# A change to a kernel

A Trainium2 kernel in Tile. Each change is traced through the code before it is run; then its result is given, and at the end why.

## The inputs

From the reference program:

~~~python
D_MODEL = 1024
BATCH = 1
SEQ = 256
DEPTH = 2
CHUNK = 64
N_A_LAYERS = max(1, DEPTH // 2)
N_B_LAYERS = DEPTH - N_A_LAYERS
GLA_HEADS = 4
GLA_DK = D_MODEL // 2 // GLA_HEADS
GLA_DV = D_MODEL // GLA_HEADS
GLA_GATE_RANK = 16
GLA_GATE_TAU = 16.0
GLA_HK = GLA_HEADS * GLA_DK
GLA_HV = GLA_HEADS * GLA_DV
GLA_IN = 2 * GLA_HK + 2 * GLA_HV + GLA_GATE_RANK
DIFF_HEADS = 8
DIFF_DH = D_MODEL // (2 * DIFF_HEADS)
DIFF_DV = 2 * DIFF_DH
DIFF_QK = DIFF_HEADS * DIFF_DH
Q_BLOCK = 128
REL_BUCKETS = 32
REL_MAX_DIST = 128
MOE_GROUPS = 4
MOE_EXPERTS_PER_GROUP = 4
MOE_EXPERTS = MOE_GROUPS * MOE_EXPERTS_PER_GROUP
MOE_TOPK = 2
MOE_FF = D_MODEL // 2
DEEPNORM_ALPHA = (2.0 * DEPTH) ** 0.25
DEEPNORM_BETA = (8.0 * DEPTH) ** -0.25
LN_EPS = 1e-5
NEG_INF = -1e30
D_CONV = 256
CONV_GROUPS = 4
CONV_WIDTH = 3
D_GMLP = 256
GMLP_HEADS = 4
GMLP_HEAD_DIM = D_GMLP // GMLP_HEADS
GMLP_CHUNK = 128
HEAD_DIM = 64
NSA_HEADS = 8
NSA_KV_HEADS = 2
NSA_GROUP = NSA_HEADS // NSA_KV_HEADS
def setup_inputs(seed=0):
    out = dict(first_inputs(seed))
    for name, value in second_inputs(seed + 1).items():
        if name != "x":
            out[name + "_2"] = value
    return out
def setup_inputs(seed=0):
    import zlib
    import numpy as np
    out = dict(_drawn_inputs(seed))
    spreads = {}
    factors = {'b_lam_k1': 8.0, 'b_lam_q2': 8.0, 'b_g_sub': 3.939, 'ck_b1_2': 2.935}
    for name, (base, spread) in spreads.items():
        noise = np.random.default_rng([zlib.crc32(name.encode()), seed]).standard_normal(out[name].shape)
        drawn = base * np.exp(spread * noise) if base else spread * noise
        out[name] = jnp.asarray(drawn.astype(out[name].dtype))
    for name, factor in factors.items():
        out[name] = (out[name] * factor).astype(out[name].dtype)
    return out
~~~

## The kernel

This version passes the check below. Parts that the changes do not touch are left out, as marked.

~~~python
import math
from contextlib import ExitStack
import concourse.bass as bass
import concourse.tile as tile
from concourse import mybir
from concourse.masks import make_identity
from concourse._compat import with_exitstack
F32 = mybir.dt.float32
F32R = mybir.dt.float32r
BF16 = mybir.dt.bfloat16
I32 = mybir.dt.int32
AF = mybir.ActivationFunctionType
# ... lines 13 to 16 left out
P = 128
T = 256
D = 1024
NK = D // P
# ... lines 21 to 37 left out
def block_kernel(ctx: ExitStack, tc: tile.TileContext, A: dict, out: bass.AP, stop=None, cap=CAP):
    nc = tc.nc
    V, S, G, PE = nc.vector, nc.scalar, nc.gpsimd, nc.tensor
    def pool(stack, **kw):
        return stack.enter_context(tc.tile_pool(**kw))
    def phase_pool(stack, name, bufs=1):
        return pool(stack, name=name, bufs=bufs, reuse_waits="tile")
    const = pool(ctx, name="const", bufs=1)
    stream = pool(ctx, name="stream", bufs=1)
    base = pool(ctx, name="base", bufs=1)
    tiny = pool(ctx, name="tiny", bufs=2)
    psum = pool(ctx, name="psum", bufs=2, space=PSUM)
    dram = pool(ctx, name="dram", bufs=1, space=DRAM)
    uid = [0]
    def nm(s):
        uid[0] += 1
        return f"{s}_{uid[0]}"
    def ps(tag):
        return psum.tile([P, 512], F32, tag=tag, name=nm(tag), bufs=4 if tag == "acc" else 2)
    next_unit = [0]
    behind = []
    def unit(sub=V):
# ... lines 60 to 63 left out
        else:
            r = stream.tile([P, UNIT], F32, tag="raw", name=f"raw{u}", bufs=RAW)
            nc.sync.dma_start(r, A["wts"][u])
        hi = stream.tile([P, UNIT], F32R, tag="hi", name=f"hi{u}", bufs=HL)
        lo = stream.tile([P, UNIT], F32R, tag="lo", name=f"lo{u}", bufs=HL)
        for c in range(2):
            s = slice(c * UNIT // 2, (c + 1) * UNIT // 2)
            for ins in split(hi[:, s], lo[:, s], r[:, s], sub):
                queue_behind(ins)
        return hi, lo
    def queue_behind(ins):
        for b in behind:
            if b.ins.engine == ins.ins.engine:
                tc.add_manual_dep(ins.ins, b.ins.name,
                                  mybir.DependencyInfo(mybir.DependencyClass.NoSync, mybir.DependencyReason.DATA),
                                  reason="issue order")
    def mm3(o, lh, ll, rh, rl, start, stop):
        PE.matmul(o, lh, rh, start=start, stop=False)
        PE.matmul(o, lh, rl, start=False, stop=False)
        return PE.matmul(o, ll, rh, start=False, stop=stop)
    def split(hi, lo, src, sub=V):
        return [S.copy(hi, src), sub.tensor_tensor(lo, src, hi, op=ALU.subtract)]
    def row_bcast(eng, dst, src, offset, n):
        eng.dma_start(dst, bass.AP(tensor=src.tensor, offset=src.offset + offset, ap=[[0, dst.shape[0]], [1, n]]))
    x32 = base.tile([P, NK, T], F32, tag="x32", name="x32_0")
    first = stream.tile([P, UNIT], F32, tag="raw", name="raw0", bufs=RAW)
    for q in range(2):
        nc.sync.dma_start(x32[:, q * 4:q * 4 + 4, :], A["xT"][:, q * 4:q * 4 + 4, :])
        nc.sync.dma_start(first[:, q * 1024:q * 1024 + 1024], A["wts"][0][:, q * 1024:q * 1024 + 1024])
    ident = const.tile([P, P], F32, name="ident")
    make_identity(nc, ident)
    io = const.tile([P, P], F32, name="io")
    G.iota(io, pattern=[[1, P]], base=1, channel_multiplier=0, allow_small_or_imprecise_dtypes=True)
# ... lines 97 to 104 left out
    V.tensor_scalar(upper, jp, 0.0, None, op0=ALU.is_gt)
# ... lines 106 to 108 left out
    V.tensor_scalar(lower64, jp, 0.0, None, op0=ALU.is_lt)
# ... lines 110 to 115 left out
    V.tensor_scalar(mask_ge, jp, 0.0, None, op0=ALU.is_ge)
# ... lines 117 to 124 left out
    V.tensor_scalar(cmp_neg, cmp_end, 0.0, NEG, op0=ALU.is_gt, op1=ALU.mult)
    cmp_01 = const.tile([P, 2, 15], F32, name="cmp_01")
    V.tensor_scalar(cmp_01, cmp_end, 0.0, None, op0=ALU.is_le)
    halves_of = const.tile([P, 2, 31], F32, name="halves_of")
    for i in range(2):
        V.tensor_tensor(halves_of[:, i, :], ident[:, i * 64:i * 64 + 31], ident[:, i * 64 + 32:i * 64 + 63], op=ALU.add)
    base_e = const.tile([P, 4], F32, name="base_e")
    G.memset(base_e, math.e)
    def load_router(layer):
        rw = const.tile([P, NK, 20], F32, tag="route_w", name=nm("route_w"))
        rb = const.tile([P, 20], F32, tag="route_b", name=nm("route_b"))
        tc.keep_in_program_order(S.dma_start(rw, A["route_w"][layer]))
        row_bcast(S, rb, A["route_b"], layer * 20, 20)
        return rw, rb
    def rsqrt(dst, var, n):
        t = tiny.tile([P, 4], F32, tag="rs", name=nm("rs"), bufs=4)
        V.tensor_scalar(t[:, :n], var, EPS, None, op0=ALU.add)
        G.tensor_tensor(dst, t[:, :n], mhalf[:, :n], op=ALU.pow)
    def neg_scores(out, neg_max, p, bias):
        V.tensor_tensor_reduce(out, p, bias, scale=-1.0, scalar=3e38, op0=ALU.add, op1=ALU.min, accum_out=neg_max)
    ax = base.tile([P, 2, D], F32, name="ax")
    def new_pair():
        return (base.tile([P, NK, T], F32R, tag="xh", name=nm("xh")),
                base.tile([P, NK, T], F32R, tag="xl", name=nm("xl")))
    ln_idx = [0]
    def load_gb():
        i = ln_idx[0]
        ln_idx[0] += 1
        gb = base.tile([P, 2, D], F32, tag="gb", name=nm("gb"))
# ... lines 154 to 160 stand in the diff
            if tb:
                with tc.issue_after(self.last.ins):
                    return self._high(tb)
            return self._high(tb)
        def _high(self, tb):
            with tc.high_priority(200):
                return self._rows(tb)
        def _rows(self, tb):
            r, accs = ax[:, tb, :], self.accs[tb]
            halves = [slice(h * 512, (h + 1) * 512) for h in range(2)]
            sums = tiny.tile([P, 2], F32, tag="lns", name=nm("lns"))
            sq = tiny.tile([P, 1], F32, tag="lnq", name=nm("lnq"))
            mean = tiny.tile([P, 1], F32, tag="lnm", name=nm("lnm"))
# ... lines 174 to 182 stand in the diff
            with first:
                for h, sl in enumerate(halves):
                    V.scalar_tensor_tensor(accs[h], r[:, sl], mean, self.gb[:, 0, sl], op0=ALU.add, op1=ALU.mult)
            V.tensor_scalar(var, sq, 1.0 / D, EPS, op0=ALU.mult, op1=ALU.add)
            self.alone = [square, G.tensor_tensor(rs, var, mhalf[:, :1], op=ALU.pow)]
            with second:
                for h, sl in enumerate(halves):
                    self.last = V.scalar_tensor_tensor(r[:, sl], accs[h], rs, self.gb[:, 1, sl],
                                                       op0=ALU.mult, op1=ALU.add)
            return r
        def transposed(self, tb, r, put):
            for q in range(2):
                pt = ps("acc")
                for i in range(4):
                    k = q * 4 + i
                    PE.transpose(pt[:, i * P:(i + 1) * P], r[:, k * P:(k + 1) * P], ident)
                last = put((slice(None), slice(q * 4, q * 4 + 4), slice(tb * P, tb * P + P)),
                    pt.rearrange("p (a b) -> p a b", a=4))
            return last
    def ln_to_T(ln):
        pair = new_pair()
        def step(tb, second=None):
            r = ln.rows(tb)
            if second:
                behind[:] = ln.alone[1:]
                second()
            with tc.high_priority(200):
                behind[:] = ln.transposed(tb, r, lambda sl, p: split(pair[0][sl], pair[1][sl], p))
# ... lines 211 to 217 left out
    def mm_B(o, x, u, cb):
        wh, wl = u
        for k in range(NK):
            s = slice(k * 256 + cb * P, k * 256 + cb * P + P)
            mm3(o[:, :T], wh[:, s], wl[:, s], x[0][:, k, :], x[1][:, k, :], k == 0, k == NK - 1)
    def mm_A(o, x, u, tb, half=None, late=False):
        wh, wl = u
        ts_ = slice(tb * P, tb * P + P)
        n = 256 if half is None else 512
        blocks = [(kk, kk + (4 * half if half else 0)) for kk in range(UNIT // n)]
# ... lines 228 to 230 left out
        for i, ((kk, k), (part, w)) in enumerate(terms):
            last = PE.matmul(o[:, :n], x[part][:, k, ts_], w[:, kk * n:kk * n + n],
                             start=i == 0 and blocks[0][1] == 0,
                             stop=i == len(terms) - 1 and blocks[-1][1] == NK - 1)
        return last
    def out_proj(y, us, tb, accs, first=0, start=True, stop=True):
        ts_ = slice(tb * P, tb * P + P)
        for n, (wh, wl) in enumerate(us):
            order = [(kb, h, p) for kb in range(2) for h in range(2) for p in ((0, wh), (0, wl), (1, wh))]
            if n == 0:
                order.sort(key=lambda o: o[2][0])
            if n == len(us) - 1:
                order.sort(key=lambda o: o[1])
            for i, (kb, h, (part, w)) in enumerate(order):
                k = first + n * 2 + kb
                s = slice(kb * 1024 + h * 512, kb * 1024 + h * 512 + 512)
                PE.matmul(accs[h], y[part][:, k, ts_], w[:, s],
                          start=start and n == 0 and not any(o[1] == h for o in order[:i]),
                          stop=stop and n == len(us) - 1 and not any(o[1] == h for o in order[i + 1:]))
    def rows_to_T(r, y, tb, k0, nk, tags):
        for q in range(0, nk, 4):
            n = min(4, nk - q)
            pt = ps(tags[(q // 4) % len(tags)])
            for i in range(n):
                PE.transpose(pt[:, i * P:(i + 1) * P], r[:, (q + i) * P:(q + i + 1) * P], ident)
            sl = (slice(None), slice(k0 + q, k0 + q + n), slice(tb * P, tb * P + P))
            last = split(y[0][sl], y[1][sl], pt[:, :n * P].rearrange("p (a b) -> p a b", a=n))
        return last
    def gla():
        with ExitStack() as st:
# ... lines 261 to 263 left out
            for q in range(4):
                sl = (slice(None), slice(q * 2, q * 2 + 2), slice(None))
                split(x[0][sl], x[1][sl], x32[sl])
            wlr = c.tile([P, NK, 16], F32, name="wlr")
            S.dma_start(wlr, A["gla_lr"])
            wg2 = c.tile([33, 512], F32, name="wg2")
            V.memset(wg2, 0.0)
            S.dma_start(wg2[0:16, :], A["a_w_gate2"][0])
            S.dma_start(wg2[32:33, :], A["a_b_gate"])
# ... lines 273 to 275 left out
            pk = [ps("acc"), ps("acc")]
            for half in range(2):
                for tb in range(2):
                    mm_A(pk[tb], x, us[half], tb, half)
            pl = ps("ma")
            for k in range(NK):
                PE.matmul(pl[:16, :T], wlr[:, k, :], x32[:, k, :], start=k == 0, stop=k == NK - 1)
            S.copy(lrT[0:16, :], pl[:16, :T])
            v = [c.tile([P, D], F32, tag=f"v{tb}", name=f"v{tb}") for tb in range(2)]
            def values(h):
                us = [unit(), unit()]
                po = [ps("ma"), ps("mb")]
                for half in range(2):
                    for tb in range(2):
                        mm_A(po[tb], x, us[half], tb, half)
# ... lines 291 to 294 left out
            y = c.tile([P, 2, D], F32, name="y")
            zs = y[:, 0, :].rearrange("p (a b) -> p a b", a=2)
            t = y[:, 1, :].rearrange("p (a b) -> p a b", a=2)
            for tb in range(2):
                z = ps("acc")
# ... lines 300 to 303 left out
            S.activation(t, t, AF.Exp, scale=-1.0)
# ... lines 305 to 307 left out
            for tb in range(2):
                after = ps("acc")
                PE.matmul(after, lower64, la[:, tb, :], start=True, stop=True)
                S.activation(kd[:, tb, :], after, AF.Exp, scale=1.0 / 16.0)
                V.tensor_tensor(kd[:, tb, :], pk[tb], kd[:, tb, :], op=ALU.mult)
            dec = c.tile([P, 4, 4], F32, name="dec")
            pd = ps("acc")
# ... lines 315 to 318 left out
            S.activation(dec.rearrange("p a b -> p (a b)"), pd[:, :16], AF.Exp, scale=1.0 / 16.0)
# ... lines 320 to 322 left out
            for i in range(2):
                u = unit()
                for cb in range(2):
                    o = ps(("ma", "mb")[cb])
# ... lines 327 to 329 left out
            tc.keep_in_program_order(S.dma_start(ax, A["x"].rearrange("o (t p) d -> p (o t) d", p=P)))
# ... lines 331 to 334 left out
            gb = load_gb()
            sg = c.tile([P, 2, D], F32, name="sg")
# ... lines 337 to 339 left out
            def norm(tb):
                ss = tiny.tile([P, 4], F32, tag="ss", name=nm("ss"))
                rs = tiny.tile([P, 4], F32, tag="rs4", name=nm("rs4"))
                for h in range(4):
                    sl = slice((h % 2) * 256, (h % 2) * 256 + 256)
                    S.activation(y[:, tb, h * 256:(h + 1) * 256], po[tb][h // 2][:, sl], AF.Square, scale=1.0 / 16.0,
                                 accum_out=ss[:, h:h + 1])
                rsqrt(rs, ss, 4)
                V.tensor_tensor(sg[:, tb, :], sg[:, tb, :], gn, op=ALU.mult)
                for h in range(4):
                    sl = slice((h % 2) * 256, (h % 2) * 256 + 256)
# ... lines 351 to 354 left out
            def new_keys(tb):
                for hp in range(2):
                    pkv = [ps(("ma", "mb")[hp]) for _ in range(2)]
                    added[tb, hp] = pkv
                    for i in range(2):
                        h = hp * 2 + i
                        for half in range(2):
                            pt = slice(half * 64, half * 64 + 64)
                            last = PE.matmul(pkv[half][:, i * 256:(i + 1) * 256], kd[pt, tb, h * P:(h + 1) * P],
                                             v[tb][pt, h * 256:(h + 1) * 256], start=True, stop=True)
                return last
            def gate(ch, hf):
                tb, half = divmod(ch, 2)
                if hf == 0:
                    gates[ch] = ps("acc")
                last = mm_A(gates[ch], x, ur[half * 2 + hf], tb, hf)
                if hf == 1:
                    S.activation(sg[:, tb, half * 512:(half + 1) * 512], gates[ch], AF.Silu)
                return last
            def read(ch):
                tb, half = divmod(ch, 2)
                pt = slice(half * 64, half * 64 + 64)
                if half == 0:
                    po[tb] = [ps("acc"), ps("acc")]
                cur = w.tile([P, 4, 256], F32, tag="state", name=nm("state"))
                for hp in range(2):
                    pkv = added[tb, hp][half]
                    if ch == 0:
                        V.tensor_copy(cur[:, hp * 2:hp * 2 + 2, :].rearrange("p a b -> p (a b)"), pkv)
                    else:
                        for i in range(2):
                            h = hp * 2 + i
                            V.scalar_tensor_tensor(cur[:, h, :], state[0][:, h, :], dec[:, h, ch:ch + 1],
                                                   pkv[:, i * 256:(i + 1) * 256], op0=ALU.mult, op1=ALU.add)
                for h in range(4):
                    last = PE.matmul(po[tb][h // 2][pt, (h % 2) * 256:(h % 2) * 256 + 256],
                                     qT[:, h, ch * 64:(ch + 1) * 64], cur[:, h, :], start=True, stop=True)
                state[0] = cur
                return last
            gates, yTs = {}, []
            def turn(tb):
                yT = [c.tile([P, NK, P], F32R, tag=t, name=nm("yT")) for t in (f"v{tb}", ("la", "kd")[tb])]
                yTs.append(yT)
                behind[:] = rows_to_T(y[:, tb, :], yT, 0, 0, NK, ("ma", "mb"))
# ... lines 399 to 402 left out
            last = None
            for piece, *args in pieces:
                with (tc.issue_after(last.ins) if last else ExitStack()):
                    ins = piece(*args)
                last = ins or last
            us += [unit(), unit()]
            accs = []
            for tb in range(2):
                if tb:
                    turn(1)
                accs.append([ps("acc"), ps("acc")])
                out_proj(yTs[tb], us, 0, accs[tb])
            return LN(gb, accs), scratch, router
    def moe(layer, ln, wr, rb):
        XX = new_pair()
        xT = base.tile([P, NK, T], F32, tag="x32", name=nm("x32"))
        Xr = [[t[:, tb * 4:(tb + 1) * 4, :].rearrange("p a b -> p (a b)") for tb in range(2)] for t in XX]
        with ExitStack() as st:
            c = phase_pool(st, f"moe{layer}")
            w = phase_pool(st, f"moew{layer}", 2)
            sel_iota = io
            if cap != P:
                sel_iota = c.tile([P, P], F32, name="sel_iota")
                V.tensor_copy(sel_iota, io)
                V.memset(sel_iota[:, cap:], -1.0)
            oh = c.tile([P, 2, 4], F32, name="oh")
            posp = c.tile([P, 2, 4], F32, name="posp")
# ... lines 430 to 432 left out
            cnti = c.tile([P, 1], I32, name="cnti")
            def first_max(eq, val, mx):
                m = tiny.tile([P, 1], F32, tag="fm", name=nm("fm"))
                V.tensor_scalar(eq, val, mx, None, op0=ALU.is_equal)
                V.tensor_tensor(eq, eq, rev, op=ALU.mult)
                V.reduce_max(m, eq, axis=AX)
                return V.tensor_scalar(eq, eq, m, None, op0=ALU.is_equal)
            routed, chosen = {}, []
            def logits(tb):
                pl = ps("ma")
                for k in range(NK):
                    PE.matmul(pl[:, :20], xT[:, k, tb * P:(tb + 1) * P], wr[:, k, :], start=k == 0, stop=k == NK - 1)
                return pl
            def route(tb, pl):
                lg = c.tile([P, 20], F32, name=nm("lg"))
                V.tensor_tensor(lg, pl[:, :20], rb, op=ALU.add)
# ... lines 449 to 451 left out
                pp = ps("ma")
                for t in range(tb + 1):
                    PE.matmul(pp[:, 0:4], upper if t == tb else ones, oh[:, t, :], start=t == 0, stop=t == tb)
                V.scalar_tensor_tensor(posp[:, tb, :], pp[:, 0:4], 1.0, oh[:, tb, :], op0=ALU.add, op1=ALU.mult)
                routed[tb] = (lg, gmax)
            def slots(tb, g):
                return V.tensor_scalar(Pm[:, tb, g, :], sel_iota, posp[:, tb, g:g + 1], None, op0=ALU.is_equal)
            def weigh(tb):
# ... lines 460 to 481 left out
                V.scalar_tensor_tensor(pr2, oh1, -2.0, pr, op0=ALU.mult, op1=ALU.add)
                V.reduce_max(m2, pr2, axis=AX)
                first_max(oh2, pr2, m2)
                V.tensor_tensor(oh1, oh1, oh2, op=ALU.add)
                V.tensor_tensor(m1, m1, m2, op=ALU.add)
# ... lines 487 to 492 left out
            def group_weights(Pg, g, tag, bank="acc"):
                p = ps(bank)
                for tb in range(2):
                    PE.matmul(p[:, 0:4], Pg(tb).bitcast(F32), comb[:, tb, g, :], start=tb == 0, stop=tb == 1)
                cs = w.tile([P, 4], F32, tag="cs" + tag, name=nm("cs"))
                V.tensor_copy(cs, p[:, 0:4])
                return cs
            def group_PT(Pg, tag, bank="acc"):
                p = ps(bank)
                for tb in range(2):
                    PE.transpose(p[:, tb * P:(tb + 1) * P], Pg(tb).bitcast(F32), ident)
                PT = w.tile([P, T], F32R, tag="PT" + tag, name=nm("PT"))
                S.copy(PT, p[:, :T])
                return PT
            def gather(Pg, rows, banks=("acc", "acc")):
                p = [ps(banks[h]) for h in range(2)]
                for h in range(2):
                    sl = slice(h * 512, (h + 1) * 512)
                    for tb in range(2):
                        for i in range(2):
                            PE.matmul(p[h], Pg(tb), Xr[i][tb][:, sl], start=tb + i == 0, stop=tb + i == 2)
                    (S.copy if h == 0 else V.tensor_copy)(rows[:, sl], p[h])
            def gathered_T(rows, put, banks=("acc", "acc")):
                for h in range(2):
                    pt = ps(banks[h])
                    for j in range(4):
# ... lines 519 to 542 stand in the diff
                        sl = slice(h * 512, (h + 1) * 512)
                        V.tensor_tensor(ax[:, tb, sl], ax[:, tb, sl], res[tb][h], op=ALU.add)
            def hidden_T(h):
                p = ps("acc")
                for i in range(4):
                    PE.transpose(p[:, i * P:(i + 1) * P], h[:, i * P:(i + 1) * P], ident)
                return hidden_parts(p)
            def hidden_parts(p):
                hh = w.tile([P, 4, P], F32R, tag="hh", name=nm("hh"))
                hl = w.tile([P, 4, P], F32R, tag="hl", name=nm("hl"))
# ... lines 553 to 562 stand in the diff
                        order.sort(key=lambda o: o[1])
                    for fb, half in order:
                        f = n * 2 + fb
                        s = slice(fb * 1024 + half * 512, fb * 1024 + half * 512 + 512)
                        mm3(ycur[0][half], hh[:, f, :], hl[:, f, :], dh[:, s], dl[:, s],
                            e % 4 == 0 and f == 0, e % 4 == 3 and f == 3)
                if e % 4 == 3 and PT is not None:
                    add(scatter(PT, *y_parts(ycur[0], *y_tile())))
            middle = []
            def GU(xg, tag, us=None):
                o = ps(tag)
                for half in range(2):
                    wh, wl = us[half] if us else unit()
                    terms = [(kk, p) for kk in range(4) for p in ((0, wh), (0, wl), (1, wh))]
                    if us:
                        terms.sort(key=lambda t: t[1][0])
                    for i, (kk, (part, weights)) in enumerate(terms):
                        last = PE.matmul(o, xg[part][:, half * 4 + kk, :], weights[:, kk * 512:kk * 512 + 512],
                                  start=half == 0 and i == 0, stop=half == 1 and i == len(terms) - 1)
                    middle[half:] = [last]
                return o
            def prepare(g):
                Pg = lambda tb: Pm[:, tb, g, :]
                if g:
                    for tb in range(2):
                        slots(tb, g)
                rows = base.tile([P, D], F32, tag="x32", name=nm("xrow"))
                gather(Pg, rows)
                return rows, Pg
            gathered = []
            def prepared(rows, Pg):
                res = [w.tile([P, NK, P], F32R, tag=f"xg{i}", name=nm("xg")) for i in range(2)]
                def put(ks, p):
                    gathered[:] = split(res[0][:, ks, :], res[1][:, ks, :], p)
                gathered_T(rows, put)
                return res, Pg
            u0 = [unit(G)]
            lgs = []
            def parts(tb, sub, *ahead):
                behind[:] = ahead
                for ins in split(Xr[0][tb], Xr[1][tb], ax[:, tb, :], sub):
                    queue_behind(ins)
            for tb in range(2):
                with tc.high_priority(200):
                    r = ln.rows(tb)
                    if tb:
                        parts(0, G, *ln.alone)
                    act = ln.transposed(tb, r, lambda sl, p: S.copy(xT[sl], p))
                    if tb:
                        with tc.issue_after(ln.last.ins):
                            route(0, lgs[0])
                            slots(0, 0)
                        behind[:] = chosen
                        u0.append(unit())
                    lgs.append(logits(tb))
            parts(1, G, act)
            with tc.high_priority(200):
                route(1, lgs[1])
                slot = slots(1, 0)
            behind[:] = [act, slot]
# ... lines 623 to 628 stand in the diff
                if e % 4 == 0:
                    xg, Pg = nxt
                pg_ = GU(xg, "ma", None if e else u0)
                with tc.issue_after(middle[0].ins):
                    if e == 0:
                        for tb in range(2):
                            weigh(tb)
                            queue_behind(S.mul(ax[:, tb, :], ax[:, tb, :], ALPHA))
                        pc = ps("acc")
                        for tb in range(2):
                            PE.matmul(pc[:, 0:4], ones, oh[:, tb, :], start=tb == 0, stop=tb == 1)
                        V.reduce_max(cnt, pc[:, 0:4], axis=AX)
                        V.tensor_copy(cnti, cnt)
                    if e % 4 == 0:
                        cs = group_weights(Pg, g, "")
                        PT = group_PT(Pg, "")
                if pend:
                    hT = hidden_T(pend[1])
                sgt = w.tile([P, 512], F32, tag="sg", name=nm("sg"))
                S.activation(sgt, pg_, AF.Silu)
                if e % 4 == 3 and g < 3:
                    nxt = prepare(g + 1)
                pu_ = GU(xg, "mb")
                h = w.tile([P, 512], F32, tag="h", name=nm("h"))
# ... lines 653 to 710 stand in the diff
        c = base.tile([32, 2048], F32, tag="gb", name="relb")
        tab, oneh, rows = c[:, 0:8], c[:, 512:896], c[0:8, 1024:1408]
        tc.keep_in_program_order(S.dma_start(tab, A["rel_table"]))
        S.dma_start(oneh, A["buckets"])
        p = ps("acc")
        PE.matmul(p[0:8, :384], tab, oneh, start=True, stop=True)
        S.copy(rows, p[0:8, :384])
        S.dma_start(once, rows)
        S.dma_start(scratch, bass.AP(tensor=once.tensor, offset=once.offset, ap=[[0, P], [384, 8], [1, 384]]))
        return scratch
    def diff(scratch, ln):
        x, ln_step = ln_to_T(ln)
        with ExitStack() as st:
            c = phase_pool(st, "diff")
            w = phase_pool(st, "diffw", 2)
            Tb = c.tile([P, 8, 256], F32, name="Tb")
            ks = [c.tile([P, 2, 2, T], F32, tag=f"ks{hq}", name=f"ks{hq}") for hq in range(2)]
            qz = {}
            wTs = c.tile([P, 8, 3, P], F32, name="wTs")
            v = c.tile([P, 2, D], F32, name="v")
            def proj_v(h, lead=None):
                us = [unit()]
                if not lead:
                    us.append(unit(G))
                for tb in range(2):
                    if lead:
                        lead(tb, None if tb else lambda: us.append(unit(G)))
                    o = ps("acc")
                    for half in range(2):
                        mm_A(o, x, us[half], tb, half, lead is not None and half == 0)
                    last = S.copy(v[:, tb, h * 512:(h + 1) * 512], o)
                return tc.issue_after(last.ins)
# ... lines 743 to 745 left out
            with after:
                S.dma_start(Tb, bass.AP(tensor=scratch.tensor, offset=scratch.offset + 127,
                                        ap=[[8 * 384 - 1, P], [384, 8], [1, 256]]))
                for i, n in enumerate(("b_lam_q1", "b_lam_k1", "b_lam_q2", "b_lam_k2")):
                    row_bcast(S, lm[:, i, :], A[n], 0, 64)
                row_bcast(S, gsub, A["b_g_sub"], 0, P)
            V.memset(Tb[0:64, :, 192:256], NEG)
            lsum = c.tile([P, 2], F32, name="lsum")
            for i in range(2):
                lsc = w.tile([P, 64], F32, tag="lsc", name=nm("lsc"))
                V.scalar_tensor_tensor(lsc, lm[:, 2 * i, :], 1.0, lm[:, 2 * i + 1, :], op0=ALU.mult, op1=ALU.mult,
                                       accum_out=lsum[:, i:i + 1])
# ... lines 758 to 760 left out
            V.tensor_scalar(lam, lam, LAMBDA_INIT, None, op0=ALU.add)
            V.tensor_scalar(gsub, gsub, 1.0 - LAMBDA_INIT, None, op0=ALU.mult)
            def proj_qk(i, j, cb, u):
                o = ps("acc")
                mm_B(o, x, u, cb)
                if i % 2 == 0:
# ... lines 767 to 770 left out
                    for par in range(2):
                        rows = slice(par * 64, par * 64 + 64)
                        S.mul(qz[j, i // 2][rows, par, cb, :], o[rows, :T], 0.125)
                else:
                    copy = V.tensor_copy if (i, j) == (3, 1) else S.copy
                    copy(ks[j][:, i // 2, cb, :], o[:, :T])
# ... lines 777 to 781 left out
            def fill_v(tb):
                if tb == 0:
                    held["v"] = [unit(), unit()]
                o = ps("acc")
                for half in range(2):
                    mm_A(o, x, held["v"][half], tb, half)
                S.copy(v[:, tb, 512:1024], o)
            xs = base.tile([P, 2 * D], F32, tag="x32", name=nm("xs"))
            waiting = [xs[:, 1024:1280], xs[:, 1280:1536], xs[:, 0:512], xs[:, 512:1024]]
            sums = [c.tile([P, 2], F32, name=f"sum{n}") for n in range(4)]
            prs = {}
            def scores(hq, t, i):
                qb, first = t // 2, hq * 4 + t % 2
                nk = P * (qb + 1)
                if i == 0:
                    pr, sm = waiting[t].rearrange("p (a b) -> p a b", a=2), sums[t]
# ... lines 798 to 801 left out
                p = ps("ma")
                for o in range(2):
                    PE.matmul(p[:, o * nk:(o + 1) * nk], qz[hq, i][:, t % 2, o, qb * P:(qb + 1) * P],
                              ks[hq][:, i, o, :nk], start=True, stop=True)
                for o in range(2):
                    neg_scores(pr[:, o, :], mx[:, o:o + 1], p[:, o * nk:(o + 1) * nk], Tb[:, first + 2 * o, 256 - nk:])
                for o in range(2):
                    S.activation(pr[:, o, :], pr[:, o, :], AF.Exp, scale=-1.0, bias=mx[:, o:o + 1],
                                 accum_out=sm[:, o:o + 1])
                V.reciprocal(sm, sm)
                if i == 1:
                    V.tensor_scalar(sm, sm, lam, None, op0=ALU.mult)
                    for o in range(2):
                        act = S.activation(pr[:, o, :], pr[:, o, :], AF.Copy, scale=sm[:, o:o + 1])
                        last = V.scalar_tensor_tensor(pr[:, o, :], waiting[t].rearrange("p (a b) -> p a b", a=2)[:, o, :],
                                               sums[t][:, o:o + 1], pr[:, o, :], op0=ALU.mult, op1=ALU.subtract)
                    prs[hq, t] = pr
                    return [act, last]
            def weights_T(hq, t, bank="mb"):
# ... lines 821 to 824 left out
                for i in range(n):
                    last = PE.transpose(pt[:, i * P:(i + 1) * P],
                                        pr[:, i // (qb + 1), (i % (qb + 1)) * P:(i % (qb + 1) + 1) * P], ident)
                S.copy(wTs[:, first:first + 3:2, qb:qb + qb + 1, :],
                       pt[:, :n * P].rearrange("p (a b c) -> p a b c", a=2, b=qb + 1))
                return tc.issue_after(last.ins)
            gb = load_gb()
            router = load_router(1)
            yh = [Tb[:, 0:4, :].rearrange("p (a b) c -> p a (b c)", a=2), xs.rearrange("p (a b) -> p a b", a=4)[:, 0:2, :]]
            yTs = []
            def values(hq, bank):
                p = [ps(bank), ps(bank)]
                for qb in range(2):
                    for i in range(4):
                        h = hq * 4 + i
                        for kb in range(qb + 1):
                            last = PE.matmul(p[qb][:, i * P:(i + 1) * P], wTs[:, h, qb + kb, :],
# ... lines 842 to 844 left out
                    for i in range(4):
                        S.activation(yh[hq][:, qb, i * P:(i + 1) * P], p[qb][:, i * P:(i + 1) * P], AF.Square,
                                     scale=128.0 ** -0.5, accum_out=ss[:, i:i + 1])
                    rsqrt(rs, ss, 4)
                    for i in range(4):
                        V.scalar_tensor_tensor(yh[hq][:, qb, i * P:(i + 1) * P], p[qb][:, i * P:(i + 1) * P],
                                               rs[:, i:i + 1], gsub, op0=ALU.mult, op1=ALU.mult)
                return tc.issue_after(last.ins)
            def values_T(hq):
                yTs.append([c.tile([P, 4, T], F32R, tag=f"ks{hq}", name=f"yh{hq}"),
                            c.tile([P, 4, T], F32R, tag="qz", name=f"yl{hq}", bufs=2)])
                for qb in range(2):
                    last = rows_to_T(yh[hq][:, qb, :], yTs[hq], qb, 0, 4, ("mb",))
# ... lines 858 to 885 left out
            accs = [[ps("acc"), ps("acc")] for _ in range(2)]
# ... lines 887 to 907 left out
    def ffn(ln):
        x, ln_step = ln_to_T(ln)
        with ExitStack() as st:
# ... lines 911 to 913 left out
                return (w.tile([P, T], F32R, tag="hh", name=nm("hh"), bufs=4),
                        w.tile([P, T], F32R, tag="hl", name=nm("hl"), bufs=4))
            def down(f, hT, dw, tb):
                fb = f % 2
                for h in range(2):
                    s = slice(fb * 1024 + h * 512, fb * 1024 + h * 512 + 512)
                    mm3(accs[tb][h], hT[0][:, tb * P:(tb + 1) * P], hT[1][:, tb * P:(tb + 1) * P],
                        dw[0][:, s], dw[1][:, s], f == 0, f == nf - 1)
# ... lines 922 to 931 left out
            def rows_gu(ug, uu, tb, late=False):
                pg, pu = ps("ma"), ps("mb")
                mm_A(pg, x, ug, tb, None, late)
                mm_A(pu, x, uu, tb)
                with tc.high_priority(400):
                    sg = w.tile([P, 256], F32, tag="sg", name=nm("sg"))
# ... lines 938 to 941 left out
            def rows_T(h, hTs, tb, tag):
# ... lines 943 to 946 left out
                for fb in range(2):
                    last = split(hTs[fb][0][:, ts_], hTs[fb][1][:, ts_], pt[:, fb * P:(fb + 1) * P])
# ... lines 949 to 954 left out
            gb = load_gb()
            accs = [[ps("acc") for _ in range(2)] for _ in range(2)]
# ... lines 957 to 961 left out
            for pair in range(1, FF_PAIRS - 1):
                ug, uu = unit(), unit()
                dw = None
                for fb in range(2):
                    f = pair * 2 + fb
                    pg, pu = ps("ma"), ps("mb")
                    mm_B(pg, x, ug, fb)
                    mm_B(pu, x, uu, fb)
                    sg = w.tile([P, T], F32, tag="sg", name=nm("sg"))
# ... lines 971 to 973 left out
                    hT = h_pair(f)
# ... lines 975 to 994 left out
    def mixer(l, ln):
        x, ln_step = ln_to_T(ln)
        with ExitStack() as st:
# ... lines 998 to 1022 left out
                o = ps("ma")
                mm_A(o, x, us[0], tb, None, True)
                S.copy(vv[:, tb, :], o[:, :256])
                pgs.append(ps("mb"))
# ... lines 1027 to 1033 left out
            for i in range(2):
                o = ps(("ma", "mb")[i])
                mm_B(o, x, uc, i)
                for par in range(2):
                    rows = slice(par * 64, par * 64 + 64)
                    for g in range(2):
                        a = o[g * 64:(g + 1) * 64, par:T]
                        src = bass.AP(tensor=a.tensor, offset=a.offset, ap=[a.ap[0], [16, 2], [2, 8], [16, 15]])
# ... lines 1042 to 1055 left out
                o = ps("acc")
# ... lines 1057 to 1060 left out
                p = ps("ma")
# ... lines 1062 to 1072 left out
                p = ps("mb")
# ... lines 1074 to 1084 left out
                o = ps("acc")
# ... lines 1086 to 1092 left out
            p = ps("acc")
# ... lines 1094 to 1100 left out
            p = ps("acc")
# ... lines 1102 to 1111 left out
                o = ps("acc")
# ... lines 1113 to 1137 left out
            p = ps("ma")
# ... lines 1139 to 1144 left out
            p = ps("mb")
# ... lines 1146 to 1156 left out
                o = ps("acc")
# ... lines 1158 to 1162 left out
                    p = ps("acc")
# ... lines 1164 to 1181 left out
                pc = ps("ma")
# ... lines 1183 to 1200 left out
                pt = ps("mb")
# ... lines 1202 to 1209 left out
            def scores(n):
# ... lines 1211 to 1214 left out
                p = [ps("ma"), ps("ma")]
# ... lines 1216 to 1222 left out
                for g in range(2):
# ... lines 1224 to 1230 left out
                    for i in range(per):
                        S.activation(pr3[:, i, :], pr3[:, i, :], AF.Exp, scale=-1.0, bias=mx[:, i:i + 1],
                                     accum_out=ss[:, i:i + 1])
# ... lines 1234 to 1241 left out
                pt = ps("mb")
# ... lines 1243 to 1252 left out
                    oacc[qb] = ps("acc").rearrange("p (a b) -> p a b", a=4)
# ... lines 1254 to 1263 left out
            gb = load_gb()
# ... lines 1265 to 1288 left out
            accs = [[None, None], [None, None]]
            def out_part(tb, h, k):
                if k == 0:
                    accs[tb][h] = ps("acc")
# ... lines 1293 to 1338 left out
    try:
# ... lines 1340 to 1356 left out
        for tb in range(2):
            r = ln.rows(tb)
            for h in range(2):
                sl = slice(h * 512, (h + 1) * 512)
# ... lines 1361 to 1363 left out
def _layout(inputs):
# ... lines 1365 to 1369 left out
    def halves(w):
        n = w.shape[1] // 512
        return w.reshape(2, 4, P, n, 512).transpose(3, 0, 2, 1, 4).reshape(2 * n, P, UNIT)
    def rows(w):
# ... lines 1374 to 1418 left out
    at = 0
# ... lines 1420 to 1463 left out
def kernel(**inputs):
# ... lines 1465 to 1469 left out
    A = {k[3:]: nc.dram_tensor(k, a.shape, mybir.dt.from_np(a.dtype), kind="ExternalInput").ap()
# ... lines 1471 to 1476 left out
~~~

## The check

Each version is built for the chip and then run in the instruction-level simulator with its race detector on. The run must end, and the outputs must be finite and agree with the reference within bounds. A version can fail by a data race, a semaphore race, a deadlock, NaN or inf, wrong values, a read of memory that it has not written, or a refusal by the build. The simulator fills memory that was never written with NaN and refuses most reads of bytes that still belong to an earlier tile. Tile gives a tile its slot at its first write; tiles of one tag take their slots in the order in which the code first writes them, while other ready work may be reordered; a deadlock over slots is found when the kernel is built.

## Change 1, to the kernel above

~~~diff
--- before.py
+++ after.py
@@ -154,7 +154,8 @@
         row_bcast(S, gb.rearrange("p a b -> p (a b)"), A["lnp"], i * 2 * D, 2 * D)
         return gb
     class LN:
-        def __init__(self, gb, accs, scale=1.0, ahead=()):
+        def __init__(self, gb, accs, scale=1.0, ahead=(), then=None):
+            self.then = then
             self.gb, self.accs, self.scale = gb, accs, scale
             self.last, self.ahead = None, ahead
         def rows(self, tb):
@@ -174,9 +175,10 @@
             var = tiny.tile([P, 1], F32, tag="lnv", name=nm("lnv"))
             rs = tiny.tile([P, 1], F32, tag="rstd", name=nm("rstd"))
             unread = base.tile([P, D], BF16, tag="unread", name=nm("unread"))
-            for h, sl in enumerate(halves):
-                V.scalar_tensor_tensor(r[:, sl], accs[h], self.scale, r[:, sl], op0=ALU.mult, op1=ALU.add,
-                                       accum_out=sums[:, h:h + 1])
+            with tc.issue_after(self.then.ins) if self.then else ExitStack():
+                for h, sl in enumerate(halves):
+                    V.scalar_tensor_tensor(r[:, sl], accs[h], self.scale, r[:, sl], op0=ALU.mult, op1=ALU.add,
+                                           accum_out=sums[:, h:h + 1])
             V.tensor_scalar(mean, sums[:, 0:1], sums[:, 1:2], -1.0 / D, op0=ALU.add, op1=ALU.mult)
             square = S.activation(unread, r, AF.Square, bias=mean, accum_out=sq)
             first, second = [tc.issue_after(i.ins) for i in self.ahead] if self.ahead and tb == 0 else [ExitStack()] * 2
@@ -519,24 +521,25 @@
                         k = h * 4 + j
                         PE.transpose(pt[:, j * P:(j + 1) * P], rows[:, k * P:(k + 1) * P], ident)
                     put(slice(h * 4, h * 4 + 4), pt.rearrange("p (a b) -> p a b", a=4))
-            hidden_last = []
+            hidden_last, y_last = [], []
             def y_parts(yacc, yh, yl):
                 for h in range(2):
                     sl = slice(h * 512, (h + 1) * 512)
-                    split(yh[:, sl], yl[:, sl], yacc[h])
+                    y_last[:] = split(yh[:, sl], yl[:, sl], yacc[h])
                 return yh, yl
             def y_tile():
                 t = base.tile([P, 2, D], F32R, tag="x32", name=nm("yhl"))
                 return t[:, 0, :], t[:, 1, :]
             def scatter(PT, yh, yl, banks=("acc", "acc")):
-                res = []
+                res = [[ps(banks[h]) for h in range(2)] for tb in range(2)]
                 for tb in range(2):
-                    res.append([ps(banks[h]) for h in range(2)])
                     for h in range(2):
-                        sl = slice(h * 512, (h + 1) * 512)
-                        PE.matmul(res[tb][h], PT[:, tb * P:(tb + 1) * P], yh[:, sl], start=True, stop=False)
-                        PE.matmul(res[tb][h], PT[:, tb * P:(tb + 1) * P], yl[:, sl], start=False, stop=True)
+                        put_back(res[tb][h], PT, tb, yh, yl, h)
                 return res
+            def put_back(o, PT, tb, yh, yl, h):
+                sl = slice(h * 512, (h + 1) * 512)
+                PE.matmul(o, PT[:, tb * P:(tb + 1) * P], yh[:, sl], start=True, stop=False)
+                return PE.matmul(o, PT[:, tb * P:(tb + 1) * P], yl[:, sl], start=False, stop=True)
             def add(res):
                 for tb in range(2):
                     for h in range(2):
@@ -553,10 +556,12 @@
                 hidden_last[:] = split(hh.rearrange("p a b -> p (a b)"), hl.rearrange("p a b -> p (a b)"), p)
                 return hh, hl
             ycur = [None]
-            def down(e, hh, hl, PT):
+            def down(e, hh, hl, PT, between=None):
                 if e % 4 == 0:
                     ycur[0] = [ps("acc"), ps("acc")]
                 for n in range(2):
+                    if n and between:
+                        between()
                     dh, dl = unit()
                     order = [(fb, half) for fb in range(2) for half in range(2)]
                     if e == 15 and n == 1:
@@ -623,6 +628,52 @@
             gb = load_gb()
             nxt = prepared(*prepare(0))
             behind[:] = [act, gathered[1]]
+            def overflow(h):
+                n_max = nc.values_load(cnti[0:1, 0:1], min_val=0, max_val=T)
+                with tc.If(n_max > cap):
+                    for g in range(4):
+                        Pf = c.tile([P, 2, P], F32R, tag="Pf", name=nm("Pf"))
+                        io2 = w.tile([P, P], F32, tag="h", name=nm("io2"))
+                        V.tensor_scalar(io2, io, float(cap), None, op0=ALU.add)
+                        for tb in range(2):
+                            V.tensor_scalar(Pf[:, tb, :], io2, posp[:, tb, g:g + 1], None, op0=ALU.is_equal)
+                        Pg = lambda tb: Pf[:, tb, :]
+                        cs = group_weights(Pg, g, "f", "ma")
+                        PT = group_PT(Pg, "f", "mb")
+                        x32g = c.tile([P, NK, P], F32, tag="x32g", name=nm("x32g"))
+                        rows = c.tile([P, D], F32, tag="wt", name=nm("wt"))
+                        gather(Pg, rows, ("ma", "mb"))
+                        gathered_T(rows, lambda ks, p: V.tensor_copy(x32g[:, ks, :], p), ("ma", "mb"))
+                        yacc = [ps("acc"), ps("acc")]
+                        for e in range(g * 4, g * 4 + 4):
+                            gu = []
+                            for which in range(2):
+                                o = ps(("ma", "mb")[which])
+                                src = (A["moe_w_gate"], A["moe_w_up"])[which]
+                                for k in range(NK):
+                                    wt = c.tile([P, D], F32, tag="wt", name=nm("wt"))
+                                    nc.sync.dma_start(wt[:, :512], src[layer, e, k * P:(k + 1) * P, :])
+                                    PE.matmul(o, x32g[:, k, :], wt[:, :512], start=k == 0, stop=k == NK - 1)
+                                gu.append(o)
+                            sgt = w.tile([P, 512], F32, tag="sg", name=nm("sg"))
+                            S.activation(sgt, gu[0], AF.Silu)
+                            h = w.tile([P, 512], F32, tag="h", name=nm("h"))
+                            V.scalar_tensor_tensor(h, sgt, cs[:, e % 4:e % 4 + 1], gu[1], op0=ALU.mult, op1=ALU.mult)
+                            p = ps("ma")
+                            for i in range(4):
+                                PE.transpose(p[:, i * P:(i + 1) * P], h[:, i * P:(i + 1) * P], ident)
+                            hT = w.tile([P, 4, P], F32, tag="sg", name=nm("hTf"))
+                            V.tensor_copy(hT.rearrange("p a b -> p (a b)"), p)
+                            for f in range(4):
+                                wt = c.tile([P, D], F32, tag="wt", name=nm("wt"))
+                                nc.sync.dma_start(wt, A["moe_w_down"][layer, e, f * P:(f + 1) * P, :])
+                                for half in range(2):
+                                    PE.matmul(yacc[half], hT[:, f, :], wt[:, half * 512:(half + 1) * 512],
+                                              start=e % 4 == 0 and f == 0, stop=e % 4 == 3 and f == 3)
+                        t = [w.tile([P, D], F32R, tag=f"xg{i}", name=nm("yf")) for i in range(2)]
+                        add(scatter(PT, *y_parts(yacc, *t), ("ma", "mb")))
+                return hidden_T(h)
+            rest = []
             pend = None
             for e in range(16):
                 g = e // 4
@@ -653,58 +704,21 @@
                 V.scalar_tensor_tensor(h, sgt, cs[:, e % 4:e % 4 + 1], pu_, op0=ALU.mult, op1=ALU.mult)
                 if e % 4 == 3 and g < 3:
                     nxt = prepared(*nxt)
-                if pend:
+                if e == 15:
+                    down(pend[0], *hT, None, lambda: rest.append(overflow(h)))
+                elif pend:
                     down(pend[0], *hT, pend[2])
                 pend = (e, h, PT)
-            hT = hidden_T(pend[1])
-            down(15, *hT, None)
+            down(15, *rest[0], None)
             behind[:] = hidden_last
             y = y_parts(ycur[0], *y_tile())
-            n_max = nc.values_load(cnti[0:1, 0:1], min_val=0, max_val=T)
-            with tc.If(n_max > cap):
-                for g in range(4):
-                    Pf = c.tile([P, 2, P], F32R, tag="Pf", name=nm("Pf"))
-                    io2 = w.tile([P, P], F32, tag="h", name=nm("io2"))
-                    V.tensor_scalar(io2, io, float(cap), None, op0=ALU.add)
+            accs = [[ps("acc") for h in range(2)] for tb in range(2)]
+            with ExitStack() as order:
+                for h in range(2):
                     for tb in range(2):
-                        V.tensor_scalar(Pf[:, tb, :], io2, posp[:, tb, g:g + 1], None, op0=ALU.is_equal)
-                    Pg = lambda tb: Pf[:, tb, :]
-                    cs = group_weights(Pg, g, "f", "ma")
-                    PT = group_PT(Pg, "f", "mb")
-                    x32g = c.tile([P, NK, P], F32, tag="x32g", name=nm("x32g"))
-                    rows = c.tile([P, D], F32, tag="wt", name=nm("wt"))
-                    gather(Pg, rows, ("ma", "mb"))
-                    gathered_T(rows, lambda ks, p: V.tensor_copy(x32g[:, ks, :], p), ("ma", "mb"))
-                    yacc = [ps("acc"), ps("acc")]
-                    for e in range(g * 4, g * 4 + 4):
-                        gu = []
-                        for which in range(2):
-                            o = ps(("ma", "mb")[which])
-                            src = (A["moe_w_gate"], A["moe_w_up"])[which]
-                            for k in range(NK):
-                                wt = c.tile([P, D], F32, tag="wt", name=nm("wt"))
-                                nc.sync.dma_start(wt[:, :512], src[layer, e, k * P:(k + 1) * P, :])
-                                PE.matmul(o, x32g[:, k, :], wt[:, :512], start=k == 0, stop=k == NK - 1)
-                            gu.append(o)
-                        sgt = w.tile([P, 512], F32, tag="sg", name=nm("sg"))
-                        S.activation(sgt, gu[0], AF.Silu)
-                        h = w.tile([P, 512], F32, tag="h", name=nm("h"))
-                        V.scalar_tensor_tensor(h, sgt, cs[:, e % 4:e % 4 + 1], gu[1], op0=ALU.mult, op1=ALU.mult)
-                        p = ps("ma")
-                        for i in range(4):
-                            PE.transpose(p[:, i * P:(i + 1) * P], h[:, i * P:(i + 1) * P], ident)
-                        hT = w.tile([P, 4, P], F32, tag="sg", name=nm("hTf"))
-                        V.tensor_copy(hT.rearrange("p a b -> p (a b)"), p)
-                        for f in range(4):
-                            wt = c.tile([P, D], F32, tag="wt", name=nm("wt"))
-                            nc.sync.dma_start(wt, A["moe_w_down"][layer, e, f * P:(f + 1) * P, :])
-                            for half in range(2):
-                                PE.matmul(yacc[half], hT[:, f, :], wt[:, half * 512:(half + 1) * 512],
-                                          start=e % 4 == 0 and f == 0, stop=e % 4 == 3 and f == 3)
-                    t = [w.tile([P, D], F32R, tag=f"xg{i}", name=nm("yf")) for i in range(2)]
-                    add(scatter(PT, *y_parts(yacc, *t), ("ma", "mb")))
-            accs = scatter(pend[2], *y)
-        return LN(gb, accs)
+                        last = put_back(accs[tb][h], PT, tb, *y, h)
+                        order.enter_context(tc.issue_after(last.ins))
+        return LN(gb, accs, then=y_last[1])
     def rel_bias():
         once = dram.tile([8, 384], F32, name="bias_once")
         scratch = dram.tile([P, 8, 384], F32, name="bias_dram")
~~~

### Trace

1. The diff, in order.
   - `LN.__init__` gains `then`; `_rows` puts its two first `scalar_tensor_tensor` instructions under `tc.issue_after(self.then.ins)`.
   - `y_parts` records its last split in `y_last`.
   - `scatter` makes all four PSUM tiles first and calls the new `put_back`.
   - `down` gains `between`, called before its second `unit()`.
   - The overflow branch moves into `overflow(h)`, which ends in `return hidden_T(h)`. It touches tags Pf, h, csf, PTf, x32g, wt, sg, xg0/xg1, PSUM ma/mb/acc and `ax`.
   - At e == 15, `down(14)` gets `lambda: rest.append(overflow(h))`, and `down(15)` takes `*rest[0]`.
   - The final scatter becomes an h-major loop over `accs`, with `issue_after` chained, and `LN` gets `then=y_last[1]`.

2. `then`. Is there always a value? `y_last[:] = split(...)` stores `[S.copy, sub.tensor_tensor]`, so `y_last[1]` is a VectorE instruction. The final `y_parts(ycur[0], *y_tile())` runs after `overflow`, so the entry comes from outside the If. `_rows` gets an issue edge on VectorE only, from later instructions to an earlier one, which makes no cycle. Other LN objects pass no `then` and take `ExitStack()`. The conditional expression covers the whole `with` item, so it parses as intended.

3. `scatter`. With ("ma","mb") the tiles are made ma, mb, ma, mb and first written in the same order: tb0 h0, tb0 h1, tb1 h0, tb1 h1. Each tag has 2 slots, so all four fit once p, `gu` and the others are read. With "acc" the four tiles need all four acc slots, and the y banks are released by the splits that must come first anyway. Each `put_back` opens with `start=True` and closes with `stop=True` on its own bank, so no other group's bits are cleared. The Trainium skill (PSUM) says a first_mm clears the bits of its whole bank in the quadrants written, and here each group owns its bank.

4. `between` in `down(14)`. At e = 15, `pend = (14, h14, PT)`. e % 4 is 2, so `ycur[0]` stays the two acc banks opened at e = 12. The n = 0 matmuls are issued, then `overflow` runs. `yacc` takes the other two acc slots, which makes 4. Is an acc tile still needed for the main path at that time? `hT = hidden_T(pend[1])` used one, read by its split. After each group `y_parts(yacc, ...)` reads both yacc banks, so the next group's pair or `hidden_T`'s p finds a slot. No slot cycle arises on acc. On ma/mb, pg_ and pu_ of e = 15 are read by the Silu and by the h multiply, both written before the If.

5. hh/hl: `w` has 2 slots. hh14 is in use until n = 1 of `down(14)`, and `hidden_T` inside `overflow` takes the second slot. hh13 was last read in `down(13)`, at e = 14. This fits.

6. `overflow` names. Which are captured and which are local? `Pg`, `cs`, `PT`, `rows`, `p`, `hT`, `wt`, `gu`, `sgt` and `h` are all assigned in the function, so they are local. The outer `PT` of group 3 is untouched, and the final `put_back(accs[tb][h], PT, ...)` reads the same tile as the former `pend[2]`. `cs` of the outer scope is no longer needed.

7. The parameter is itself called `h`. What does `hidden_T(h)` read at the end? By hand: the call binds h to the e = 15 tile, written by `V.scalar_tensor_tensor(h, sgt, cs[...], pu_, ...)` outside the If. Then the Python body under `with tc.If(n_max > cap):` is traced whatever the runtime value is.
   - g = 0, e = 0: `h = w.tile([P, 512], F32, tag="h", name=nm("h"))` rebinds it.
   - g = 1, e = 6: rebound again.
   - g = 3, e = 15: the last rebinding, 16 in all.
   So `return hidden_T(h)` transposes the last tile of the overflow loop, whose only writer is the instruction inside the If. The main h15 now has no reader at all. The replaced code called `hidden_T(pend[1])` before the If, with the right tile.

8. Branch not taken. The last tile's only writer never executes. Its bytes lie in one of the two slots of tag "h" in `w`. After h15 come 4 × (1 io2 + 4 h) = 20 further tiles of this tag. With strict alternation the 20th would fall on h15's own slot, so could the value be right by luck? h15 has no reader, so its slot is free as soon as it is written, and alternation is not guaranteed. Either way, those bytes were last written under an earlier tile (h15 or h14), and the transpose reads them as the new tile. The check refuses most reads of bytes that still belong to an earlier tile. The luck of the slot is not guaranteed.

9. Branch taken. h then holds the overflow rows' hidden values of expert 15, not the main rows'. `down(15, *rest[0], None)` adds their product to the main group 3 accumulator, and expert 15's main contribution is lost. That is finite but wrong.

10. Which branch runs? `cap=CAP` is printed, but the line that sets CAP is left out. `if cap != P` and slot iotas of width P bound cap by 128. 256 tokens over 4 groups average 64 per group, so the likely case is not taken. Routing values cannot be formed from the printed lines.

11. Remaining places. `n_max` loads `cnti`, written by `V.tensor_copy(cnti, cnt)` at e == 0, long before. The If's `add` writes `ax` after group 2's add, at e = 12, and before LN reads it. The final h-major loop writes accs[0][0], accs[1][0], accs[0][1], accs[1][1]. Four acc slots serve them after the splits, and the chained `issue_after` edges follow program order. `behind[:] = hidden_last` is set from the `hidden_T` outside the If. Operands there are F32R in SBUF with fp32 PSUM outputs, as in the old scatter.

12. Weighing. The rebinding of `h` is certain on every schedule. Untaken, the PE transposes in `hidden_T` read a tile whose write was skipped, while its slot holds an earlier tile. Taken, it would be wrong values. The untaken branch is the likelier, so the forecast is a refused read of another tile's data in the first MoE layer, with wrong values as the second possibility.

Verdict before the run: it reads memory that it has not written, or goes out of bounds (chance of passing: 5 in 100).

### Result

The version deadlocked.

~~~text
DeadlockException: Deadlock detected!
Tile gb_823_5231 (needed by I-5232, InstDMACopy from kernel.py::87) is waiting for a slot of tag 'gb' of pool 'base' (bufs=1); all of that tag's slots are held by gb_90_1064.
Tile acc_308_3525 (needed by I-3483, BassTileConditionalBlock from kernel.py::633) is waiting for a slot of tag 'acc' of pool 'psum' (bufs=4); only 2 of that tag's slots are held (by acc_280_3177, acc_281_3178), but this control-flow block can't start until as many are free as its body uses.
Tile raw117_5454 (needed by I-5455, InstDMACopy from kernel.py::66) is waiting for a slot of tag 'raw' of pool 'stream' (bufs=5); all of that tag's slots are held by raw112_5077, raw113_5101, raw114_5237, raw115_5302, raw116_5371.
If the tiles on a line above must be live at the same time, raise bufs= for their tag or give some of them another tag.
  line 1487, in kernel: with tile.TileContext(nc, schedule_with_timeline_sim=True) as tc:
~~~

## Why change 1 failed

Another version passed the same check. Against the failing version:

~~~diff
--- before.py
+++ after.py
@@ -633,7 +633,7 @@
                 with tc.If(n_max > cap):
                     for g in range(4):
                         Pf = c.tile([P, 2, P], F32R, tag="Pf", name=nm("Pf"))
-                        io2 = w.tile([P, P], F32, tag="h", name=nm("io2"))
+                        io2 = w.tile([P, P], F32, tag="sg", name=nm("io2"))
                         V.tensor_scalar(io2, io, float(cap), None, op0=ALU.add)
                         for tb in range(2):
                             V.tensor_scalar(Pf[:, tb, :], io2, posp[:, tb, g:g + 1], None, op0=ALU.is_equal)
@@ -644,7 +644,7 @@
                         rows = c.tile([P, D], F32, tag="wt", name=nm("wt"))
                         gather(Pg, rows, ("ma", "mb"))
                         gathered_T(rows, lambda ks, p: V.tensor_copy(x32g[:, ks, :], p), ("ma", "mb"))
-                        yacc = [ps("acc"), ps("acc")]
+                        yacc = [ps("ma"), ps("mb")]
                         for e in range(g * 4, g * 4 + 4):
                             gu = []
                             for which in range(2):
@@ -657,11 +657,11 @@
                                 gu.append(o)
                             sgt = w.tile([P, 512], F32, tag="sg", name=nm("sg"))
                             S.activation(sgt, gu[0], AF.Silu)
-                            h = w.tile([P, 512], F32, tag="h", name=nm("h"))
-                            V.scalar_tensor_tensor(h, sgt, cs[:, e % 4:e % 4 + 1], gu[1], op0=ALU.mult, op1=ALU.mult)
+                            hf = c.tile([P, D], F32, tag="wt", name=nm("hf"))
+                            V.scalar_tensor_tensor(hf[:, :512], sgt, cs[:, e % 4:e % 4 + 1], gu[1], op0=ALU.mult, op1=ALU.mult)
                             p = ps("ma")
                             for i in range(4):
-                                PE.transpose(p[:, i * P:(i + 1) * P], h[:, i * P:(i + 1) * P], ident)
+                                PE.transpose(p[:, i * P:(i + 1) * P], hf[:, i * P:(i + 1) * P], ident)
                             hT = w.tile([P, 4, P], F32, tag="sg", name=nm("hTf"))
                             V.tensor_copy(hT.rearrange("p a b -> p (a b)"), p)
                             for f in range(4):
~~~

The message's middle line gives the cause: the `tc.If` block wants `acc` slots, while only two of four are held, by `acc_280_3177` and `acc_281_3178`. These are likely `ycur[0]`.

In the body only `yacc = [ps("acc"), ps("acc")]` takes that tag: one pair for each of four groups, 8 tiles. Two slots are free, yet the block does not start, so its reservation exceeds 2; the exact number is not printed. The deciding rule comes from the message: a control-flow block starts only when as many slots are free as its body uses.

The move closes the cycle. `down(14)` calls `between()` before its second half, and `down(15, *rest[0], None)` follows. Both accumulate in `ycur[0]`, whose reader `y_parts(ycur[0], *y_tile())` comes after the block. The block waits for the pair's release, and the release waits for the block. Before the change, that `y_parts` preceded the If and could free both banks. The `raw117_5454` and `gb_823_5231` waits are likely downstream.

`yacc = [ps("ma"), ps("mb")]` takes `acc` out of the body altogether, which cures the cycle. One `yacc` tile and one `gu` tile fill each tag's two slots, and `p` follows the Silu's read of `gu[0]`.

On a chip. The build stops while the instructions are being ordered, so no program exists and nothing reaches a chip.

The trace in hindsight. Step 4 went wrong. It said "`yacc` takes the other two acc slots, which makes 4" and closed with "No slot cycle arises on acc". It assumed that the If body takes and returns slots tile by tile, so that a later group's pair reuses the earlier one's. It never asked what the block must have free before it starts. The printed code showed the warning: `ycur[0]` is now open across the If, where the old order had `y_parts` before it, and the body names 8 `acc` tiles in a four-slot tag. Step 4 also misplaces the opening: `down(12)` opens that pair during trip e = 13. Step 12 ranked a simulator fault first, though a build deadlock comes before it.

The rebinding of `h` in steps 7 to 9 is a real second fault by the code, not run. The passing version lacks it: the overflow tile is `hf`, so `return hidden_T(h)` reads the argument.

To carry over. When a Tile `If` is moved between an accumulator's first matmul and its last read, compare the slots still held at its entry with what the whole body reserves of that tag, not with the tiles alive at one moment inside it.
